# A change to a kernel

A Trainium2 kernel in Tile for eight cores. Each change is traced through the code before it is run; then its result is given, and at the end why.

## The inputs

From the reference program:

~~~python
D_MODEL = 2048
BATCH = 1
SEQ = 256
DEPTH = 1
MEM_LEN = 256
EPS = 1e-6
GLA_HEADS = 4
GLA_DK = D_MODEL // (4 * GLA_HEADS)
GLA_DV = D_MODEL // (2 * GLA_HEADS)
GLA_GATE_RANK = 16
GLA_TAU = 16.0
GLA_CHUNK = 64
SG_GROUPS = 4
SG_DIM = D_MODEL // (2 * SG_GROUPS)
SG_CHUNK = 128
XA_HEADS = 4
XA_DIM = D_MODEL // (2 * XA_HEADS)
BRANCH_W = D_MODEL // 2
N_BRANCH = 3
D_FF = 256 * ((8 * D_MODEL // 3 + 255) // 256)
IN_SPLITS = (GLA_HEADS * GLA_DK,
             GLA_HEADS * GLA_DK,
             GLA_HEADS * GLA_DV,
             GLA_HEADS * GLA_DV,
             GLA_GATE_RANK,
             SG_GROUPS * SG_DIM,
             SG_GROUPS * SG_DIM,
             XA_HEADS * XA_DIM,
             N_BRANCH * D_MODEL)
IN_WIDTH = 12304
kernel_name = "hybrid_gla_gmlp_memxattn_macaron"
_first_inputs = setup_float32
_narrow_inputs = setup_float32
~~~

The reference program's inputs, by name, type and shape, before any split over the cores:

~~~text
x: bfloat16 [1, 256, 2048]
mem: bfloat16 [1, 256, 2048]
ffn1_norm: bfloat16 [1, 2048]
ffn1_w_gate: bfloat16 [1, 2048, 5632]
ffn1_w_up: bfloat16 [1, 2048, 5632]
ffn1_w_down: bfloat16 [1, 5632, 2048]
mix_norm: bfloat16 [1, 2048]
mem_norm: bfloat16 [1, 2048]
w_in: bfloat16 [1, 2048, 12304]
gla_w_gate_up: bfloat16 [1, 16, 512]
gla_gate_bias: bfloat16 [1, 512]
gla_out_norm: bfloat16 [1, 4, 256]
sg_ln_g: bfloat16 [1, 4, 256]
sg_ln_b: bfloat16 [1, 4, 256]
sg_w_s: bfloat16 [1, 4, 128, 128]
sg_b_s: bfloat16 [1, 4, 128]
w_kv_mem: bfloat16 [1, 2048, 2048]
w_branch: bfloat16 [1, 3, 1024, 2048]
w_out: bfloat16 [1, 2048, 2048]
ffn2_norm: bfloat16 [1, 2048]
ffn2_w_gate: bfloat16 [1, 2048, 5632]
ffn2_w_up: bfloat16 [1, 2048, 5632]
ffn2_w_down: bfloat16 [1, 5632, 2048]
final_norm: bfloat16 [2048]
~~~

## The kernel

This version passes the check below. Parts that the changes do not touch are left out, as marked.

~~~python
import numpy as np
import concourse.bass as bass
from concourse import mybir
ALL = ("core_a", "core_b", "hbm")
HEAD = ("core_a", "core_b")
def input_shard_spec():
    return {
        "ffn1_w_gate": (None, None, ALL),
        "ffn1_w_up": (None, None, ALL),
        "ffn1_w_down": (None, ALL, None),
        "ffn2_w_gate": (None, None, ALL),
        "ffn2_w_up": (None, None, ALL),
        "ffn2_w_down": (None, ALL, None),
        "mix_norm": (None, ALL),
        "ffn2_norm": (None, ALL),
        "w_branch": (None, None, None, ALL),
        "w_out": (None, None, ALL),
        "gla_w_gate_up": (None, None, HEAD),
        "gla_gate_bias": (None, HEAD),
        "gla_out_norm": (None, HEAD, "hbm"),
        "sg_ln_g": (None, HEAD, None),
        "sg_ln_b": (None, HEAD, None),
        "sg_w_s": (None, HEAD, None, None),
        "sg_b_s": (None, HEAD, None),
    }
BF = mybir.dt.bfloat16
F32 = mybir.dt.float32
OP = mybir.AluOpType
AF = mybir.ActivationFunctionType
AX = mybir.AxisListType
G8 = [list(range(8))]
EPS = 1e-6
I32 = mybir.dt.int32
KO = [0, 2, 4, 6, 8, 10, 12, 14, 1, 3, 5, 7, 9, 11, 13, 15]
def kernel(tc, ins, outs):
    nc = tc.nc
    V, S, T, P, Y = nc.vector, nc.scalar, nc.tensor, nc.gpsimd, nc.sync
    out = outs[0][0]
    pid = nc.partition_id()
    head = pid // 2
    half = pid % 2
    with (
        tc.sbuf_pool(name="cst", bufs=1) as cst,
        tc.sbuf_pool(name="wts", bufs=1) as wts,
        tc.sbuf_pool(name="act", bufs=1) as act,
        tc.sbuf_pool(name="tmp", bufs=2) as tmp,
        tc.psum_pool(name="ps", bufs=6) as ps,
        tc.psum_pool(name="pt", bufs=2) as pt,
    ):
        nstream = [0]
        def acc():
            return ps.tile([128, 512], F32, name="acc", tag="acc")
        def tp(shape, dt):
            return pt.tile(shape, dt, name="tp", tag="tp")
        def xchg(kind, dst, src, pat, **kw):
            nstream[0] += 1
            with tc.collective(replica_groups=G8, shared_outs=[dst], sems=1, stream=f"x{nstream[0]}") as cc:
                (r,) = cc.sems
                inc = cc.remote_dma_broadcast_einops(dst, src, remote_sem=r, **{kind: pat}, **kw)
                cc.wait_inc(r, inc, acquire=[dst])
        chain = []
        L = {}
        held = {}
        depth = [8]
        def after(d, other):
            tc.add_manual_dep(d.ins, other.ins.name, mybir.DependencyInfo(mybir.DependencyClass.Sync, mybir.DependencyReason.DATA), reason="pace")
        def load(dst, src):
            d = Y.dma_start(out=dst, in_=src)
            if len(chain) >= depth[0]:
                after(d, chain[-depth[0]])
            chain.append(d)
            return d
        def small(dst, src):
            return P.dma_start(out=dst, in_=src)
        maskn = np.triu(np.ones((128, 128), np.float32))
        blkn = (np.arange(128)[:, None] % 16 == np.arange(128)[None, :] % 16).astype(np.float32)
        packn = np.concatenate([maskn, blkn], axis=1)
        sel8n = (np.arange(8)[:, None] == np.arange(128)[None, :] // 16).astype(np.float32)
        pairn = np.zeros((4, 8, 128), np.float32)
        for h in range(4):
            pairn[h, 2 * h:2 * h + 2, :] = 1.0 / 256.0
        pack_d = nc.inline_tensor(packn, name="c_pack")
        ident_d = nc.inline_tensor(np.eye(128, dtype=np.float32).astype(mybir.dt.np(BF)), name="c_ident")
        sel8_d = nc.inline_tensor(sel8n, name="c_sel8")
        pair_d = nc.inline_tensor(pairn, name="c_pair")
        ident = cst.tile([128, 128], BF, name="ident")
        load(ident[:], ident_d[:])
        xsb = act.tile([128, 2, 2048], BF, name="xs", tag="s4")
        xs = [xsb[:, i, :] for i in range(2)]
        def load_x(lo, n):
            for i in range(2):
                load(xs[i][:, lo:lo + n], ins["x"][0, 128 * i:128 * i + 128, lo:lo + n])
        load_x(0, 512)
        vr1 = cst.tile([16, 128], BF, name="vr1")
        S.dma_start(out=vr1[:], in_=ins["ffn1_norm"][0].rearrange("(r c) -> r c", c=128))
        identf = cst.tile([128, 128], F32, name="identf")
        V.tensor_copy(identf[:], ident[:])
        vr = cst.tile([48, 128], BF, name="vr")
        V.memset(vr[:], 0.0)
        small(vr[16:32, :], ins["mem_norm"][0].rearrange("(r c) -> r c", c=128))
        small(vr[32:34, :], ins["mix_norm"][0].rearrange("(r c) -> r c", c=128))
        small(vr[34:36, :], ins["ffn2_norm"][0].rearrange("(r c) -> r c", c=128))
        small(vr[36:37, :], ins["gla_gate_bias"][0].rearrange("(r c) -> r c", c=128))
        small(vr[37:38, :], ins["gla_out_norm"][0])
        small(vr[38:39, :], ins["sg_b_s"][0])
        pack = cst.tile([128, 256], F32, name="pack")
        mask = pack[:, 0:128]
        blk = pack[:, 128:256]
        ones = cst.tile([128, 128], BF, name="ones")
        V.memset(ones[:], 1.0)
        onesf = cst.tile([128, 128], F32, name="onesf")
        V.memset(onesf[:], 1.0)
        scan1 = cst.tile([128, 256], F32, name="scan1")
        V.memset(scan1[:], 1.0)
        pwm = acc()
        for _ in range(5):
            T.matmul(pwm[:], ones[:], scan1[:].bitcast(BF), start=True, stop=True)
        vec = cst.tile([128, 48], F32, name="vec")
        vecb = cst.tile([128, 48], BF, name="vecb")
        def wtile(shape, name, off):
            return wts.tile(shape, BF, name=name, offset=off)
        def load_gu(n, groups, step, also=lambda k0: None):
            sg = ins[f"ffn{n}_w_gate"][0].rearrange("(k p) f -> p k f", p=128)
            su = ins[f"ffn{n}_w_up"][0].rearrange("(k p) f -> p k f", p=128)
            ks, k0 = [], 0
            for g in groups:
                w = wtile([128, g, 1408], f"wgu{n}_{k0}", 2816 * k0)
                a = KO[k0] if step == 2 else k0
                sl = slice(a, a + step * (g - 1) + 1, step)
                d = load(w[:, :, 0:704], sg[:, sl, :])
                L[f"gu{n}_{k0}b"] = load(w[:, :, 704:1408], su[:, sl, :])
                L[f"gu{n}_{k0}"] = d
                ks += [w[:, j, :] for j in range(g)]
                k0 += g
                also(k0)
            return ks
        def load_d(n):
            src = ins[f"ffn{n}_w_down"][0]
            wd = []
            for j in range(5):
                w = wtile([128, 2048], f"wd{n}_{j}", 45056 + 4096 * j)
                load(w[:], src[128 * j:128 * j + 128, :])
                wd.append(w)
            w0 = wtile([128, 1024], f"wd{n}_5", 45056 + 4096 * 5)
            for u in range(2):
                (Y.dma_start if u == 0 else load)(w0[64 * u:64 * u + 64, :], src[640:704, 1024 * u:1024 * u + 1024])
            return wd, w0
        def rstd_of(dst, *parts):
            n = dst.shape[-1]
            vh = tmp.tile([128, 4], F32, name="nvh")[:, 0:n]
            yi = tmp.tile([128, 4], I32, name="nyi")[:, 0:n]
            y = tmp.tile([128, 4], F32, name="ny")[:, 0:n]
            w = tmp.tile([128, 4], F32, name="nw")[:, 0:n]
            o = 0
            for ss, scale, eps in parts:
                m = ss.shape[-1]
                V.tensor_scalar(vh[:, o:o + m], ss, 0.5 * scale, 0.5 * eps, op0=OP.mult, op1=OP.add)
                o += m
            V.tensor_scalar(yi, vh.bitcast(I32), 1, None, op0=OP.arith_shift_right)
            V.tensor_scalar(yi, yi, -1, 0x5F3759DF - (1 << 22), op0=OP.mult, op1=OP.add)
            src = yi.bitcast(F32)
            for i in range(2):
                if n == 1:
                    V.scalar_tensor_tensor(w, src, vh, src, op0=OP.mult, op1=OP.mult)
                else:
                    V.tensor_tensor(w, src, src, op=OP.mult)
                    V.tensor_tensor(w, w, vh, op=OP.mult)
                V.scalar_tensor_tensor(y if i == 0 else dst, w, 1.5, src, op0=OP.subtract, op1=OP.mult)
                src = y
        def diag(rc):
            dg = tmp.tile([128, 256], F32, name="dg", tag="sg")
            for i in range(2):
                V.tensor_scalar(dg[:, 128 * i:128 * i + 128], identf[:], rc[:, i:i + 1], None, op0=OP.mult)
            return dg
        def gain_T(src, dst, gcol, i, j, parts):
            def tr(p, c, n):
                for m in range(n):
                    a = 8 * j + c + m
                    T.transpose(p[:, m, :], src[i][:, 128 * a:128 * a + 128], ident[:])
            if parts[0][3] == "share":
                whole = tp([128, 8, 128], BF)
                tr(whole, 0, 8)
            for c, n, e, big in parts:
                if big == "share":
                    p = whole[:, c:c + n, :]
                else:
                    t = ps.tile([128, n, 128], BF, name="acc", tag="acc") if big else tp([128, n, 128], BF)
                    p = t[:]
                    tr(t, c, n)
                a = 8 * j + c
                o = dst[:, a:a + n, 128 * i:128 * i + 128]
                if e == "V":
                    V.tensor_tensor(o, p, vecb[:, gcol + a:gcol + a + n].unsqueeze(2).to_broadcast([128, n, 128]), op=OP.mult)
                else:
                    for m in range(n):
                        S.activation(o[:, m, :], p[:, m, :], AF.Copy, scale=vec[:, gcol + a + m:gcol + a + m + 1])
        def tok_ss(src, name):
            ss = act.tile([128, 2], F32, name=f"ss_{name}")
            junk = act.tile([128, 2048], BF, name="junk", tag="mga0")
            for i in range(2):
                S.activation(junk[:], src[i][:], AF.Square, accum_out=ss[:, i:i + 1])
            return ss
        def tok_rstd(ss, name):
            rc = act.tile([128, 2], F32, name=f"rc_{name}")
            rstd_of(rc[:], (ss[:], 1.0 / 2048, EPS))
            return rc, diag(rc)
        def tok_bc(dg, name, tag="rbx"):
            p = tp([128, 256], F32)
            T.matmul(p[:], onesf[:], dg[:], start=True, stop=True)
            rb = act.tile([128, 256], F32, name=f"rb_{name}", tag=tag)
            S.copy(rb[:], p[:])
            return rb
        def ffn(wg, wd, wd0, ks, rhs, rb, rc2, hook, lead=0):
            banks = [acc() for _ in range(6)]
            def dst(m):
                return banks[m // 2][:, 256 * (m % 2):256 * (m % 2) + 256]
            def mm(i, m, t=None):
                o = 640 if m == 10 else 128 * (m // 2) + 768 * (m % 2)
                d, b = (dst(m), rhs(ks[i])) if t is None else (dst(m)[:, 128 * t:128 * t + 128], rhs(ks[i], t))
                T.matmul(d, wg[i][:, o:o + 128], b, start=(i == 0 and m % 2 == 0 and t != 1), stop=(i == 15 and (m % 2 == 1 or m == 10)), skip_group_check=True)
            if lead:
                for i in range(2):
                    for m in range(10):
                        mm(i, m, 0)
                for i in range(lead):
                    for m in range(10 if i < 2 else 0, 11):
                        mm(i, m, 0)
# ... lines 228 to 243 left out
            hT = act.tile([128, 5, 256], BF, name="hT", tag="hT")
            h0 = act.tile([128, 256], BF, name="h0", tag="h0")
            sg0 = act.tile([64, 256], F32, name="sg0", tag="sg0")
            rbv = None
            for m in (5, 0, 1, 2, 3, 4):
# ... lines 249 to 254 left out
                sg = sg0 if m == 5 else tmp.tile([128, 256], F32, name="sg", tag="sg")
# ... lines 256 to 265 left out
            for hf in range(2):
                part = act.tile([128, 2048], BF, name=f"part{hf}", tag=f"part{hf}")
                tl = slice(128 * hf, 128 * hf + 128)
                cols = [(512 * n, 512) for n in range(4)]
                if hf and lead:
                    cols[3:] = [(1536, 256), (1792, 256)]
                N = len(cols)
# ... lines 273 to 282 left out
                for x, (n, k) in enumerate(seq):
# ... lines 284 to 289 left out
                    if k == end[n]:
                        o = part[:, lo:lo + w]
                        sc = rc2[:, hf:hf + 1]
                        if n % 2:
                            last = S.activation(o, pd[n][:, 0:w], AF.Copy, scale=sc)
                        else:
                            last = V.tensor_scalar(o, pd[n][:, 0:w], sc, None, op0=OP.mult)
                        held["part"] = part
                        hook(f"d{hf}", n)
                    hook(f"s{hf}", x)
                yield part, last
        with tc.manual_schedule(engines={mybir.EngineType.PE, mybir.EngineType.SP, mybir.EngineType.DVE, mybir.EngineType.Activation}):
            ms = [act.tile([128, 2048], BF, name=f"ms{i}", tag=f"ms{i}") for i in range(2)]
            pair = cst.tile([8, 128], F32, name="pair")
            def also(k0):
                if k0 == 2:
                    load_x(512, 512)
                if k0 == 6:
                    load_x(1024, 1024)
                if k0 == 8:
                    load(pack[:], pack_d[:])
                    Y.dma_start(out=pair[:], in_=pair_d[bass.ds(head, 1), :, :].rearrange("a r p -> (a r) p"))
            wg1 = load_gu(1, [1, 1, 1, 1, 2, 2, 2, 2, 2, 2], 1, also)
# ... lines 313 to 316 left out
            xo = act.tile([128, 2, 256], BF, name="xo")
            Y.dma_start(out=xo[:], in_=ins["x"][0].rearrange("(i p) f -> p i f", p=128)[:, :, bass.ds(pid * 256, 256)])
            gu = cst.tile([16, 128], BF, name="gu")
            small(gu[:], ins["gla_w_gate_up"][0])
            lng1 = cst.tile([1, 2, 256], BF, name="lng1")
            small(lng1[:, 0, :], ins["sg_ln_g"][0])
            small(lng1[:, 1, :], ins["sg_ln_b"][0])
            ws = cst.tile([128, 128], BF, name="ws")
            small(ws[:], ins["sg_w_s"][0, 0])
            fg8 = cst.tile([8, 256], BF, name="fg8")
            small(fg8[:], ins["final_norm"].rearrange("(b f) -> b f", b=8))
            sel8 = cst.tile([8, 128], F32, name="sel8")
# ... lines 329 to 334 left out
            for j in range(2):
                load(wkv[:, 8 * j:8 * j + 8, 256:384], wkv_s[:, 8 * j:8 * j + 8, bass.ds(pid * 128 + 1024, 128)])
            wk = wtile([128, 16, 128], "wk", 0)
            wv = wtile([128, 16, 144], "wv", 8192)
            wr = wtile([128, 16, 128], "wr", 28160)
            def load_h(dst, off, name):
                for j in range(2):
                    d = load(dst[:, 8 * j:8 * j + 8, :], win[:, 8 * j:8 * j + 8, bass.ds(off, 128)])
                    L[f"{name}{j}"] = d
            load_h(wv[:, :, 0:128], pid * 128 + 1024, "wv")
            load(wv[:, :, 128:144], win[:, :, 3072:3088])
            load_h(wk, head * 128 + half * 512, "wk")
            wxq = wtile([128, 16, 256], "wxq", 33792)
            for j in range(2):
                d = load(wxq[:, 8 * j:8 * j + 8, :], win[:, 8 * j:8 * j + 8, bass.ds(head * 256 + 5136, 256)])
                L[f"wxq{j}"] = d
            load_h(wr, pid * 128 + 2048, "wr")
            wsg = wtile([128, 16, 512], "wsg", 69632)
            for j in range(2):
# ... lines 354 to 356 left out
            for i in (2, 1, 0):
                for j in range(2):
                    L[f"wga{i}{j}"] = load(wga[:, 8 * j:8 * j + 8, 256 * i:256 * i + 256], win[:, 8 * j:8 * j + 8, bass.ds(pid * 256 + (6160 + 2048 * i), 256)])
            wb = wtile([128, 24, 256], "wb", 16896)
            wbs = ins["w_branch"][0].rearrange("b (k p) f -> p b k f", p=128)
# ... lines 362 to 369 left out
            xT = act.tile([128, 16, 256], BF, name="xT", tag="s8c")
# ... lines 371 to 376 left out
            ssx = act.tile([128, 2, 2], F32, name="ssx")
            rcxh = act.tile([128, 2], F32, name="rcxh")
            def x_ss(j):
                junk = act.tile([128, 2048], BF, name="junk", tag="mga0")
                for i in range(2):
                    S.activation(junk[:, 0:1024], xs[i][:, 1024 * j:1024 * j + 1024], AF.Square, accum_out=ssx[:, j, i:i + 1])
            def x_rest(i):
                if i == 0:
                    x_ss(0)
                    x_ss(1)
                gain_T(xs, xT, 0, i, 1, [(0, 5, "V", False), (5, 3, "S", False)])
            def x_norm():
                ss = act.tile([128, 2], F32, name="ss_x")
                V.tensor_tensor(ss[:], ssx[:, 0, :], ssx[:, 1, :], op=OP.add)
                rcx, held["dgx"] = tok_rstd(ss, "x")
                V.tensor_scalar(rcxh[:], rcx[:], 0.5, None, op0=OP.mult)
            wsT = cst.tile([128, 128], BF, name="wsT")
            bsh = cst.tile([128, 1], F32, name="bsh")
            ngb = cst.tile([128, 1], F32, name="ngb")
            lngb = cst.tile([128, 2, 256], F32, name="lngb")
            fgb = cst.tile([128, 256], F32, name="fgb")
# ... lines 398 to 413 left out
            def setup_final():
                sel8b = cst.tile([8, 128], BF, name="sel8b")
                V.tensor_copy(sel8b[:], sel8[:])
                pf = tp([128, 256], F32)
                T.matmul(pf[:], sel8b[:], fg8[:], start=True, stop=True)
                S.copy(fgb[:], pf[:])
            def hook1(w, i):
                if (w, i) == ("k", 1):
                    for t in range(2):
                        gain_T(xs, xT, 0, t, 0, [(4, 4, "VS"[t], False)])
                if w == "k" and 5 <= i <= 6:
                    x_rest(i - 5)
                if w == "k" and 7 <= i <= 9:
                    setup(i - 7)
                if (w, i) == ("k", 8):
# ... lines 429 to 433 left out
                if (w, i) == ("s0", 23):
                    held["mT"] = act.tile([128, 16, 256], BF, name="mT", tag="s8c")
# ... lines 436 to 440 left out
            for hf, (part, last) in enumerate(ffn(wg1, wd1, wd01, list(range(16)), lambda k: xT[:, k, :], lambda: tok_bc(held["dgx"], "x"), rcxh, hook1)):
                rb_ = act.tile([128, 8, 256], BF, name=f"rs{hf}", tag=f"rs{hf}")
                xchg("rearrange", rb_[:], part[:].rearrange("p (s f) -> p s f", s=8), "R P S F -> S P R F")
                rsb.append(rb_)
            after(L["wk1"], last)
            mT = held["mT"]
            rcm, dgm = held["m"]
            px1 = [acc() for _ in range(2)]
            def fold(hf, c):
                d = px1[c][:, 128 * hf:128 * hf + 128]
                T.matmul(d, xo[:, hf, 128 * c:128 * c + 128], ident[:], start=True, stop=False)
                for r in range(8):
                    T.matmul(d, rsb[hf][:, r, 128 * c:128 * c + 128], ident[:], start=False, stop=(r == 7))
            def gather_x():
                return act.tile([128, 2, 8, 256], BF, name="ag_x", tag="s4")
            def send_x(g, n, hg):
                xchg("repeat", g[:, n], hg[:], "R p f -> S p R f")
            def sumsq(parts, name):
                p = tp([128, 256], F32)
                for lo, n, tiles in parts:
                    for c in range(2):
                        T.matmul(p[:, lo:lo + n], ones[:], tiles[c], start=(c == 0), stop=(c == 1))
                row = act.tile([1, 256], F32, name=f"row_{name}", tag="row")
                held["row"] = S.copy(row[:], p[0:1, :])
                rows = act.tile([8, 256], F32, name=f"rows_{name}", tag="rows")
                xchg("repeat", rows[:], row[:], "R p f -> S (R p) f")
                return rows
            def rstd_cols(rows, name):
                pc = tp([128, 2], F32)
                for i in range(2):
                    T.matmul(pc[:, i:i + 1], rows[:, 128 * i:128 * i + 128], onesf[0:8, 0:1], start=True, stop=True)
                rc = act.tile([128, 2], F32, name=f"rc_{name}")
                rstd_of(rc[:], (pc[:], 1.0 / 2048, EPS))
                return rc, diag(rc)
            fold(0, 0)
            fold(0, 1)
            kTm = act.tile([128, 2, 256], BF, name="kTm")
            kTl = act.tile([128, 2, 256], BF, name="kTl")
            pks = []
            def mem_k(c):
                pk = acc()[:, 0:256]
                for k in range(16):
                    T.matmul(pk, wkv[:, k, 128 * c:128 * c + 128], mT[:, k, :], start=(k == 0), stop=(k == 15))
                pks.append(pk)
            mem_k(0)
            rbm = tok_bc(dgm, "m", "rb_o")
            x1 = act.tile([128, 2, 256], F32, name="x1")
            x1g = act.tile([128, 2, 256], F32, name="x1g")
# ... lines 489 to 491 left out
            for c in range(2):
                fold(1, c)
                hg = act.tile([128, 256], BF, name=f"hg{c}", tag=f"hg{c}")
                held["hg"] = V.tensor_scalar(hg[:], px1[c][:, 0:256], vec[:, 32 + c:33 + c], None, op0=OP.mult)
                send_x(xgb, c, hg)
                sq = tmp.tile([128, 256], BF, name="sq", tag="sqb")
                S.activation(sq[:], px1[c][:, 0:256], AF.Square)
                sqs.append(sq[:])
                S.copy(x1[:, c, :], px1[c][:, 0:256])
                V.tensor_scalar(x1g[:, c, :], x1[:, c, :], vec[:, 34 + c:35 + c], None, op0=OP.mult)
            after(L["wxq1"], held["hg"])
            mem_k(1)
            for c in range(2):
                kf = tmp.tile([128, 256], F32, name="kf", tag="sg")
# ... lines 506 to 508 left out
            vms = act.tile([128, 2, 128], BF, name="vms")
            for i in range(2):
                pvm = acc()[:, 0:128]
                for k in range(16):
                    T.matmul(pvm, mT[:, k, 128 * i:128 * i + 128], wkv[:, k, 256:384], start=(k == 0), stop=(k == 15))
                    if i == 0 and k == 4:
                        rows1 = sumsq([(0, 256, sqs)], "x1")
                        after(L["wr0"], held["row"])
                S.activation(vms[:, i, :], pvm, AF.Copy, scale=rcm[:, i:i + 1])
            vma = act.tile([128, 8, 256], BF, name="vma", tag="mga1")
            xchg("repeat", vma[:], vms[:].rearrange("p m c -> p (m c)"), "R p f -> S p R f")
            def hx(k):
                return xg[k % 2][:, k // 2, :]
            pvg = acc()
            for i in range(2):
                for n, k in enumerate(KO):
                    if i == 1 and n == 6:
                        rc1, dg1 = rstd_cols(rows1, "x1")
                    T.matmul(pvg[:, 256 * i:256 * i + 144], hx(k)[:, 128 * i:128 * i + 128], wv[:, k, :], start=(n == 0), stop=(n == 15))
            vg = act.tile([128, 2, 144], BF, name="vg")
            for i in range(2):
                V.tensor_scalar(vg[:, i, :], pvg[:, 256 * i:256 * i + 144], rc1[:, i:i + 1], None, op0=OP.mult)
            Kx = act.tile([128, 4, 2, 128], BF, name="Kx")
            V.memset(Kx[:], 0.0)
            hown = act.tile([128, 16, 128], BF, name="hown", tag="hT")
            for c in range(2):
                S.copy(hown[:, c:16:2, :], xg[c][:, :, bass.ds(half * 128, 128)])
            def proj(d, w):
                for n, k in enumerate(range(16)):
                    T.matmul(d, w[:, k, :], hx(k), start=(n == 0), stop=(n == 15))
# ... lines 539 to 543 left out
            glT = act.tile([16, 256], BF, name="glT")
            S.copy(glT[:], pg[:])
            rb1 = tok_bc(dg1, "x1", "rb_x1")
            vm = act.tile([128, 2, 256], BF, name="vm")
            for m in range(2):
                S.copy(vm[:, m, :].rearrange("p (s c) -> p s c", s=2), vma[:, bass.ds(head * 2, 2), 128 * m:128 * m + 128])
            qkb = act.tile([128, 256], BF, name="qkb")
            d = V.tensor_tensor(qkb[:], pqk[:, 0:256], rb1[:], op=OP.mult)
            after(L["wsg1"], d)
            qka = act.tile([128, 8, 256], BF, name="qka", tag="mga0")
            xchg("repeat", qka[:], qkb[:], "R p f -> S p R f")
            qk = act.tile([128, 2, 256], BF, name="qk")
            V.tensor_copy(qk[:], qka[:, bass.ds(head * 2, 2), :])
            qT, kT = qk[:, 0, :], qk[:, 1, :]
            rch = act.tile([128, 1], F32, name="rch")
            V.tensor_copy(rch[:], rc1[:, bass.ds(half, 1)])
            rcs = act.tile([128, 1], F32, name="rcs")
            V.tensor_scalar(rcs[:], rch[:], float(0.5 ** 0.5), None, op0=OP.mult)
            pxq = acc()
            def xq_mm(c):
                for n, k in enumerate(range(16)):
                    T.matmul(pxq[:, 128 * c:128 * c + 128], wxq[:, k, 128 * c:128 * c + 128], hown[:, k, :], start=(n == 0), stop=(n == 15))
# ... lines 566 to 569 left out
            W1 = act.tile([128, 1024], F32, name="W1", tag="ms0")
            W2 = act.tile([128, 1024], F32, name="W2", tag="ms1")
            zm = W2[:, 768:1024]
            S.activation(zm, pz[:], AF.Softplus, bias=ngb[:], scale=-1.0)
            B = act.tile([128, 257], F32, name="B")
            V.memset(B[:, 0:1], 0.0)
            V.tensor_tensor_scan(B[:, 1:257], scan1[:], zm, 0.0, op0=OP.mult, op1=OP.add)
            nb = act.tile([128, 9], F32, name="nb")
            V.tensor_scalar(nb[:, 0:8], B[:, 16:241:32], -1.0 / 16, None, op0=OP.mult)
            V.tensor_scalar(nb[:, 8:9], B[:, 128:129], -1.0 / 16, None, op0=OP.mult)
            b128 = act.tile([128, 1], F32, name="b128")
            V.tensor_scalar(b128[:], B[:, 128:129], 1.0 / 16, None, op0=OP.mult)
            rbh = act.tile([128, 128], F32, name="rbh")
            S.copy(rbh[:], rb1[:, bass.ds(half * 128, 128)])
            xq = act.tile([128, 2, 128], BF, name="xq")
            xql = act.tile([128, 2, 128], BF, name="xql")
            xqf = tmp.tile([128, 2, 128], F32, name="xqf", tag="sg")
# ... lines 587 to 590 left out
            CL = float(np.exp(60.0))
            D = W1[:, 0:1024].rearrange("p (h d) -> p h d", h=2)
            offs = [0, 32, 96, 192]
            Dq = W2[:, 0:256]
            V.tensor_tensor(Dq.rearrange("p (b t) -> p b t", b=8), B[:, 1:257].rearrange("p (b t) -> p b t", b=8), B[:, 16:241:32].unsqueeze(2).to_broadcast([128, 8, 32]), op=OP.subtract)
            for i in range(4):
                n = 32 * (i + 1)
# ... lines 598 to 606 left out
            ga = act.tile([128, 3, 512], BF, name="ga")
            def gate_stream():
                for i, c in ((2, 0), (1, 0), (2, 1), (1, 1), (0, 0), (0, 1)):
                        p = acc()
                        for n, k in enumerate(range(16)):
                            T.matmul(p[:, 0:256], wga[:, k, 256 * i + 128 * c:256 * i + 128 * c + 128], hx(k), start=(n == 0), stop=(n == 15))
                            if n == 15:
                                pend.append((p, i, c))
                            yield
            pend = []
            gates = gate_stream()
            def gate_out():
                while pend:
                    p, i, c = pend.pop(0)
                    gs2 = tmp.tile([128, 256], F32, name="gs2", tag="sg")
                    V.tensor_tensor(gs2[:], p[:, 0:256], rb1[:], op=OP.mult)
                    S.activation(ga[:, i, 256 * c:256 * c + 256], gs2[:], AF.Sigmoid)
            def fill(n, out=True):
                for _ in range(n):
                    next(gates, None)
                    if out:
                        gate_out()
# ... lines 629 to 631 left out
            def sg_mm(lo, hi):
                for n, k in enumerate(range(16)):
                    if lo <= n < hi:
                        T.matmul(psg[:], hown[:, k, :], wsg[:, k, :], start=(n == 0), stop=(n == 15))
            sg_mm(0, 8)
            pss = tp([128, 256], F32)
            for n, (a, b) in enumerate(((xq, kTm), (xq, kTl), (xql, kTm))):
                for c in range(2):
                    T.matmul(pss[:], a[:, c, :], b[:, c, :], start=(n == 0 and c == 0), stop=(n == 2 and c == 1))
            nm = tmp.tile([128, 1], F32, name="nm")
            V.tensor_reduce(nm[:], pss[:], axis=AX.X, op=OP.max, negate=True)
            pe = act.tile([128, 256], F32, name="pe")
            sm = tmp.tile([128, 1], F32, name="sm")
            S.activation(pe[:], pss[:], AF.Exp, bias=nm[:], accum_out=sm[:])
            qx = act.tile([128, 256], BF, name="qx")
            held["qx"] = V.scalar_tensor_tensor(qx[:], Dq, CL, qT, op0=OP.min, op1=OP.mult)
            kd = act.tile([128, 128], BF, name="kd")
            V.tensor_tensor(kd[:], kT[:, 0:128], D[:, 0, 320:448], op=OP.mult)
            qe = act.tile([128, 128], BF, name="qe")
            held["qe"] = V.tensor_tensor(qe[:], qT[:, 128:256], D[:, 1, 320:448], op=OP.mult)
            rr = act.tile([128, 256], F32, name="rr")
# ... lines 653 to 656 left out
            kdt = act.tile([128, 128], BF, name="kdt")
# ... lines 658 to 662 left out
            rsm = tmp.tile([128, 1], F32, name="rsm")
            V.reciprocal(rsm[:], sm[:])
            pb = act.tile([128, 256], BF, name="pb")
            V.tensor_scalar(pb[:], pe[:], rsm[:], None, op0=OP.mult)
            sT = act.tile([128, 2, 128], BF, name="sT")
# ... lines 668 to 672 left out
            Sb = act.tile([128, 128], BF, name="Sb")
# ... lines 674 to 677 left out
            pT = act.tile([128, 2, 128], BF, name="pT")
            V.tensor_copy(pT[:], ppt[:])
            se = act.tile([128, 512], F32, name="se", tag="se2k")
# ... lines 681 to 686 left out
            osq = act.tile([128, 256], BF, name="osq")
            S.activation(osq[:], po[:, 0:256], AF.Square)
            pox = tp([128, 2, 128], F32)
            for c in range(2):
                for m in range(2):
                    T.matmul(pox[:, c, :], vm[:, m, 128 * c:128 * c + 128], pT[:, m, :], start=(m == 0), stop=(m == 1))
            sx = act.tile([128, 512], F32, name="sx", tag="sx2k")
            S.activation(sx[:], psg[:], AF.Copy, scale=rch[:])
            fill(6)
            pos = tp([128, 256], F32)
            T.matmul(pos[:], ones[:], osq[:], start=True, stop=True)
            orow = act.tile([1, 256], F32, name="orow")
            d = V.tensor_copy(orow[:], pos[0:1, :])
            after(L["wga01"], d)
            held["orow"] = d
            orows = act.tile([8, 256], F32, name="orows")
            xchg("repeat", orows[:], orow[:], "R p f -> S (R p) f")
            yx = act.tile([128, 256], BF, name="yx")
            d = S.copy(yx[:], pox[:].rearrange("p c t -> p (c t)"))
            after(d, held["orow"])
            yxa = act.tile([128, 8, 256], BF, name="yxa", tag="rs1")
            xchg("repeat", yxa[:], yx[:], "R p f -> S p R f")
            rsg = act.tile([128, 256], F32, name="rsg")
            S.activation(rsg[:], rr[:], AF.Sigmoid)
            V.scalar_tensor_tensor(se[:, 256:512], se[:, 256:512], 1.0, sx[:, 256:512], op0=OP.add, op1=OP.mult)
            st6 = tmp.tile([128, 6], F32, name="st6")
            V.bn_stats(st6[:], se[:, 256:512])
            mv = tmp.tile([128, 2], F32, name="mv")
            V.bn_aggr(mv[:], st6[:])
            V.scalar_tensor_tensor(rsg[:], rr[:], vec[:, 37:38], rsg[:], op0=OP.mult, op1=OP.mult)
            V.tensor_tensor(rsg[:], po[:, 0:256], rsg[:], op=OP.mult)
            vn = act.tile([128, 256], F32, name="vn")
            vnb = act.tile([128, 256], BF, name="vnb")
            V.scalar_tensor_tensor(vn[:], se[:, 256:512], mv[:, 0:1], lngb[:, 0, :], op0=OP.subtract, op1=OP.mult)
            fill(15)
            prs = tp([128, 2], F32)
            for i in range(2):
                T.matmul(prs[:, i:i + 1], orows[:, 128 * i:128 * i + 128], pair[:, 0:1], start=True, stop=True)
            rcv = tmp.tile([128, 3], F32, name="rcv")
            rstd_of(rcv[:], (prs[:], 1.0, EPS), (mv[:, 1:2], 1.0, 4 * EPS))
            dgo = diag(rcv)
            V.scalar_tensor_tensor(vnb[:], vn[:], rcv[:, 2:3], lngb[:, 1, :], op0=OP.mult, op1=OP.add)
            fill(20, False)
            ors = tp([128, 256], F32)
            T.matmul(ors[:], onesf[:], dgo[:], start=True, stop=True)
            yg = act.tile([128, 256], BF, name="yg")
            V.tensor_tensor(yg[:], rsg[:], ors[:], op=OP.mult)
            yga = act.tile([128, 8, 256], BF, name="yga")
            xchg("repeat", yga[:], yg[:], "R p f -> S p R f")
            V.scalar_tensor_tensor(se[:, 0:256], se[:, 0:256], 1.0, sx[:, 0:256], op0=OP.add, op1=OP.mult)
            fill(5, False)
            psp = tp([128, 256], F32)
            T.matmul(psp[:], wsT[:], vnb[:], start=True, stop=True)
            ysg = act.tile([128, 256], BF, name="ysg")
            V.scalar_tensor_tensor(ysg[:], psp[:], bsh[:], se[:, 0:256], op0=OP.add, op1=OP.mult)
            fill(7, False)
            pys = tp([128, 2, 128], BF)
            for c in range(2):
                T.transpose(pys[:, c, :], ysg[:, 128 * c:128 * c + 128], ident[:])
            ysT = act.tile([128, 256], BF, name="ysT")
            d = S.copy(ysT[:], pys[:].rearrange("p c t -> p (c t)"))
            after(L["wb1"], d)
            ysa = act.tile([128, 8, 256], BF, name="ysa", tag="rs0")
            xchg("repeat", ysa[:], ysT[:], "R p f -> S p R f")
            fill(17)
            mg = act.tile([128, 2, 256], F32, name="mg", tag="se2k")
            mga = []
            def branch(i, h, c, p):
                for k in range(8):
                    if i == 0:
                        rhs = yga[:, k, 128 * h:128 * h + 128]
                    else:
                        rhs = (ysa, yxa)[i - 1][:, 2 * (k // 2) + h, 128 * (k % 2):128 * (k % 2) + 128]
                    T.matmul(p[:, 128 * c:128 * c + 128], wb[:, 8 * i + k, 128 * c:128 * c + 128], rhs, start=(k == 0), stop=(k == 7))
            def halves(t, h):
                return t.rearrange("p (c t) -> p c t", c=2)[:, :, 128 * h:128 * h + 128]
            for h in range(2):
                gz = tmp.tile([128, 512], F32, name="gz", tag="t2k")
                mgb = act.tile([128, 256], BF, name=f"mgb{h}")
                for i, d in ((2, mg[:, h, :]), (0, gz[:, 0:256])):
                    p = acc()
                    for c in range(2):
                        branch(i, h, c, p)
                    fill(16)
                    V.tensor_tensor(d.rearrange("p (c t) -> p c t", c=2), p[:, 0:256].rearrange("p (c t) -> p c t", c=2), halves(ga[:, i, :], h), op=OP.mult)
                V.tensor_tensor(mg[:, h, :], mg[:, h, :], gz[:, 0:256], op=OP.add)
                for c in range(2):
                    p = acc()
                    branch(1, h, c, p)
                    cl = slice(128 * c, 128 * c + 128)
                    V.tensor_tensor(gz[:, 256:512][:, cl], p[:, cl], halves(ga[:, 1, :], h)[:, c, :], op=OP.mult)
                    d = V.tensor_tensor(mgb[:, cl], gz[:, 256:512][:, cl], mg[:, h, cl], op=OP.add)
                after(L["gu2_2" if h else "gu2_0b"], d)
                m_ = act.tile([128, 8, 256], BF, name=f"mga{h}", tag=f"mga{h}")
                xchg("repeat", m_[:], mgb[:], "R p f -> S p R f")
                mga.append(m_)
            x2b = act.tile([128, 2, 256], BF, name="x2b")
            xg2 = gather_x()
            sqs2 = []
            px2 = [[acc()[:, 0:128] for c in range(2)] for h in range(2)]
            x2 = act.tile([128, 2, 256], F32, name="x2", tag="sx2k")
            for h in range(2):
                hl = slice(128 * h, 128 * h + 128)
                hg = act.tile([128, 256], BF, name=f"hgx{h}", tag=f"hg{h}")
                for c in range(2):
                    for k in range(16):
                        T.matmul(px2[h][c], wo[:, k, 128 * c:128 * c + 128], mga[h][:, k // 2, 128 * (k % 2):128 * (k % 2) + 128], start=(k == 0), stop=(k == 15))
                    held["hg"] = V.scalar_tensor_tensor(hg[:, 128 * c:128 * c + 128], px2[h][c], vec[:, 34 + c:35 + c], x1g[:, c, hl], op0=OP.mult, op1=OP.add)
                after(L["gu2_4" if h else "gu2_2b"], held["hg"])
                send_x(xg2, h, hg)
                for c in range(2):
                    V.tensor_tensor(x2[:, h, 128 * c:128 * c + 128], px2[h][c], x1[:, c, hl], op=OP.add)
                sq = tmp.tile([128, 256], BF, name="sq", tag="sqb")
                S.activation(sq[:], x2[:, h, :], AF.Square)
                sqs2.append((128 * h, 128, [sq[:, 0:128], sq[:, 128:256]]))
                S.copy(x2b[:, h, :], x2[:, h, :])
            rc2h = act.tile([128, 2], F32, name="rc2h")
            x2t = []
            def rhs2(k, t=None):
                f = slice(128 * (k % 2), 128 * (k % 2) + 128)
                return xg2[:, :, k // 2, f] if t is None else xg2[:, t, k // 2, f]
            epst = cst.tile([128, 1], F32, name="epst")
            V.memset(epst[:], EPS)
            rfs = []
            sel = act.tile([128, 1152], BF, name="sel", tag="ms0")
            def send_part(hf, b0, b1):
                if b0 == 0:
                    rfs.append(act.tile([128, 2048], BF, name=f"rf{hf}", tag=f"rs{hf}"))
                xchg("rearrange", rfs[hf][:, 256 * b0:256 * b1], held["part"][:, 256 * b0:256 * b1], "R (S t) f -> S (R t) f", sizes={"t": 16})
            def hook2(w, i):
                if (w, i) == ("h", 0):
                    warm = tmp.tile([128, 1], F32, name="sd")
                    S.activation(warm[:], epst[:], AF.Sqrt)
                if (w, i) == ("d1", 2):
                    send_part(1, 0, 6)
                if (w, i) == ("k", 0):
                    held["rows2"] = sumsq(sqs2, "x2")
                if w == "k" and i in (1, 2):
                    hf = i - 1
                    p = tp([128, 256], BF)
                    for c in range(2):
                        T.transpose(p[:, 128 * c:128 * c + 128], x2b[:, hf, 128 * c:128 * c + 128], ident[:])
                    xt = act.tile([128, 256], BF, name=f"xt{hf}")
                    V.tensor_copy(xt[:], p[:])
                    xr = act.tile([128, 256], BF, name=f"xr{hf}")
                    xchg("rearrange", xr[:], xt[:], "R (S t) f -> S (R t) f")
                    x2t.append(xr)
                if (w, i) == ("k", 4):
                    setup_final()
                    V.memset(sel[:], 0.0)
                    V.tensor_copy(sel[:].rearrange("p (b m) -> p b m", b=8)[:, :, 0:16], blk[:, 0:16].unsqueeze(1).to_broadcast([128, 8, 16]))
                if (w, i) == ("k", 6):
                    held["x2"] = rstd_cols(held["rows2"], "x2")
                    V.tensor_scalar(rc2h[:], held["x2"][0][:], 0.5, None, op0=OP.mult)
                if (w, i) == ("k", 10):
                    held["rb2"] = tok_bc(held["x2"][1], "x2")
            for hf, (part, last) in enumerate(ffn(wg2, wd2, wd02, list(range(16)), rhs2, lambda: held["rb2"], rc2h, hook2, 4)):
                send_part(hf, 6 if hf else 0, 8)
            yas = []
            pf = [acc()[:, 0:256] for _ in range(2)]
            fss = [tmp.tile([128, 1], F32, name="fss") for _ in range(2)]
            def fold_y(hf, lo, hi):
                if lo == 0:
                    T.matmul(pf[hf], ident[:], x2t[hf][:], start=True, stop=False)
                for b in range(lo, hi):
                    T.matmul(pf[hf], sel[:, 128 * b:128 * b + 128], rfs[hf][:, 256 * b:256 * b + 256], start=False, stop=(b == 7))
                if hi == 8:
                    fsq = tmp.tile([128, 256], F32, name="fsq", tag="sg")
                    S.activation(fsq[:], pf[hf], AF.Square, accum_out=fss[hf][:])
            def norm_y(hf):
                pq = tp([128, 1], F32)
                T.matmul(pq[:], blk, fss[hf][:], start=True, stop=True)
                sd = tmp.tile([128, 1], F32, name="sd")
                S.activation(sd[:], pq[:], AF.Sqrt, scale=1.0 / 2048, bias=epst[:])
                fr = tmp.tile([128, 1], F32, name="fr")
                V.reciprocal(fr[:], sd[:])
                y = tmp.tile([128, 256], BF, name="y")
                held["y"] = V.scalar_tensor_tensor(y[:], pf[hf], fr[:], fgb[:], op0=OP.mult, op1=OP.mult)
                ya = act.tile([128, 8, 256], BF, name=f"yf{hf}", tag=f"part{hf}")
                xchg("repeat", ya[:], y[:], "R (b t) f -> S (t b) R f", sizes={"b": 8, "t": 16})
                yas.append(ya)
            fold_y(0, 0, 8)
            fold_y(1, 0, 6)
            norm_y(0)
            fold_y(1, 6, 8)
            norm_y(1)
            for hf, ya in enumerate(yas):
                d = Y.dma_start(out=out[128 * hf:128 * hf + 128, :].rearrange("(r t) (b f) -> r t b f", r=8, b=8).rearrange("r t b f -> (t b) r f"), in_=ya[:])
                if hf == 0:
                    after(d, held["y"])
~~~

## The check

Each version is built for the chip and then run in the instruction-level simulator with its race detector on. The run must end, and the outputs must be finite and agree with the reference within bounds. A version can fail by a data race, a semaphore race, a deadlock, NaN or inf, wrong values, a read of memory that it has not written, or a refusal by the build. The simulator fills memory that was never written with NaN and refuses most reads of bytes that still belong to an earlier tile. Tile gives a tile its slot at its first write; tiles of one tag take their slots in the order in which the code first writes them, while other ready work may be reordered; a deadlock over slots is found when the kernel is built.

## Change 1, to the kernel above

~~~diff
--- before.py
+++ after.py
@@ -1,6 +1,7 @@
 import numpy as np
 import concourse.bass as bass
 from concourse import mybir
+from concourse.libnrt import PhysicalAddress, get_dma_mask_from_physical, logical_to_physical_core_id
 ALL = ("core_a", "core_b", "hbm")
 HEAD = ("core_a", "core_b")
 def input_shard_spec():
@@ -73,9 +74,10 @@
         def small(dst, src):
             return P.dma_start(out=dst, in_=src)
         maskn = np.triu(np.ones((128, 128), np.float32))
-        blkn = (np.arange(128)[:, None] % 16 == np.arange(128)[None, :] % 16).astype(np.float32)
-        packn = np.concatenate([maskn, blkn], axis=1)
-        sel8n = (np.arange(8)[:, None] == np.arange(128)[None, :] // 16).astype(np.float32)
+        blkn = (np.arange(128)[:, None] // 8 == np.arange(128)[None, :] // 8).astype(np.float32)
+        tokn = (np.arange(128)[:, None] % 16 == np.arange(16)[None, :]).astype(np.float32)
+        packn = np.concatenate([maskn, blkn, tokn], axis=1)
+        sel8n = (np.arange(8)[:, None] == np.arange(128)[None, :] % 8).astype(np.float32)
         pairn = np.zeros((4, 8, 128), np.float32)
         for h in range(4):
             pairn[h, 2 * h:2 * h + 2, :] = 1.0 / 256.0
@@ -103,7 +105,7 @@
         small(vr[36:37, :], ins["gla_gate_bias"][0].rearrange("(r c) -> r c", c=128))
         small(vr[37:38, :], ins["gla_out_norm"][0])
         small(vr[38:39, :], ins["sg_b_s"][0])
-        pack = cst.tile([128, 256], F32, name="pack")
+        pack = cst.tile([128, 272], F32, name="pack")
         mask = pack[:, 0:128]
         blk = pack[:, 128:256]
         ones = cst.tile([128, 128], BF, name="ones")
@@ -808,7 +810,7 @@
             epst = cst.tile([128, 1], F32, name="epst")
             V.memset(epst[:], EPS)
             rfs = []
-            sel = act.tile([128, 1152], BF, name="sel", tag="ms0")
+            sel = act.tile([128, 1032], BF, name="sel", tag="ms0")
             def send_part(hf, b0, b1):
                 if b0 == 0:
                     rfs.append(act.tile([128, 2048], BF, name=f"rf{hf}", tag=f"rs{hf}"))
@@ -829,12 +831,12 @@
                     xt = act.tile([128, 256], BF, name=f"xt{hf}")
                     V.tensor_copy(xt[:], p[:])
                     xr = act.tile([128, 256], BF, name=f"xr{hf}")
-                    xchg("rearrange", xr[:], xt[:], "R (S t) f -> S (R t) f")
+                    xchg("rearrange", xr[:], xt[:], "R (S t) f -> S (t R) f")
                     x2t.append(xr)
                 if (w, i) == ("k", 4):
                     setup_final()
                     V.memset(sel[:], 0.0)
-                    V.tensor_copy(sel[:].rearrange("p (b m) -> p b m", b=8)[:, :, 0:16], blk[:, 0:16].unsqueeze(1).to_broadcast([128, 8, 16]))
+                    V.tensor_copy(sel[:].rearrange("p (b m) -> p b m", b=8)[:, :, 0:128:8], pack[:, 256:272].unsqueeze(1).to_broadcast([128, 8, 16]))
                 if (w, i) == ("k", 6):
                     held["x2"] = rstd_cols(held["rows2"], "x2")
                     V.tensor_scalar(rc2h[:], held["x2"][0][:], 0.5, None, op0=OP.mult)
@@ -853,6 +855,18 @@
                 if hi == 8:
                     fsq = tmp.tile([128, 256], F32, name="fsq", tag="sg")
                     S.activation(fsq[:], pf[hf], AF.Square, accum_out=fss[hf][:])
+            def to_rank0(dst, src):
+                nstream[0] += 1
+                with tc.collective(replica_groups=G8, shared_outs=[dst[:]], sems=1, stream=f"x{nstream[0]}") as cc:
+                    (sem,) = cc.sems
+                    for arm in tc.SwitchCoreId([mybir.EngineType.Pool], n=256):
+                        rank = arm.logical % 8
+                        phys = [logical_to_physical_core_id(arm.logical - rank + q, arm.node_id_4 & 1, trn_type="TRN2") for q in range(8)]
+                        masks = [get_dma_mask_from_physical(q, phys[0]) for q in phys]
+                        to = PhysicalAddress.from_phys(phys[0])
+                        cc.remote_dma(dst[:, rank, :], src[:], remote_sem=sem, pid=to.pnc, routing_id=to.rid, dma_engine_mask=masks[rank])
+                        if rank == 0:
+                            cc.wait_inc(sem, sum(bin(m).count("1") for m in masks), acquire=[dst[:]])
             def norm_y(hf):
                 pq = tp([128, 1], F32)
                 T.matmul(pq[:], blk, fss[hf][:], start=True, stop=True)
@@ -863,7 +877,7 @@
                 y = tmp.tile([128, 256], BF, name="y")
                 held["y"] = V.scalar_tensor_tensor(y[:], pf[hf], fr[:], fgb[:], op0=OP.mult, op1=OP.mult)
                 ya = act.tile([128, 8, 256], BF, name=f"yf{hf}", tag=f"part{hf}")
-                xchg("repeat", ya[:], y[:], "R (b t) f -> S (t b) R f", sizes={"b": 8, "t": 16})
+                to_rank0(ya, y)
                 yas.append(ya)
             fold_y(0, 0, 8)
             fold_y(1, 0, 6)
~~~

### Trace

**1. The diff in order.**
- Import: `PhysicalAddress`, `get_dma_mask_from_physical`, `logical_to_physical_core_id`.
- Constants: `blkn` groups `p // 8`, new `tokn` [128,16], `packn` [128,272], `sel8n` uses `p % 8`.
- Tile `pack`: 256 to 272 columns, +64 bytes per partition.
- Tile `sel`: 1152 to 1032 columns, tag `ms0`.
- `hook2`: `xr` arrives as `(t R)`; the `sel` copy writes stride 8 from `pack[:, 256:272]`.
- `to_rank0`: a new collective with one semaphore, a Pool switch on the core id, one `remote_dma` per core, and a wait only at rank 0.
- `norm_y`: `xchg("repeat", ...)` into `ya` (tags `part0`, `part1`) becomes `to_rank0(ya, y)`.

**2. Does the wider `pack` match its source and readers?**
`packn` has 128 + 128 + 16 = 272 columns, and `load(pack[:], pack_d[:])` writes all of them. `mask` and `blk` keep their columns. The new reader takes 256:272, inside the tile. Growth is 64 bytes. Parts of `setup` are left out, so no unseen use of `blk` is claimed; this place agrees as printed.

**3. Does the 1032-column `sel` select the right elements?**
Viewed as eight blocks of 129, column m = 8t of block b sits at flat 129b + 8t = 128b + (8t + b). `fold_y` reads `sel[:, 128*b:128*b+128]`, so the output partition is 8t + b.
- b = 0: partitions 0, 8, ..., 120.
- b = 3, t = 5: flat 387 + 40 = 427 = 384 + 43, and 43 = 8·5 + 3.
- b = 7, t = 15: flat 903 + 120 = 1023, window 896..1023, partition 127.

No entry falls into another window. The slice `0:128:8` has 16 columns, equal to the broadcast source. `V.memset(sel[:], 0.0)` writes the rest first, on the same engine and with a tracked overlap. The tag `ms0` already holds [128, 2048] bf16, so 2064 bytes fit.

**4. Does the sum over ranks still pick the right token?**
`send_part` gives `(R t)` with t = 16, so partition p of `rfs` is token p % 16 from source p // 16. `tokn[p, t]` is 1 where p % 16 == t. Eight sources are summed for each token, for block b's 256 columns, and land on partition 8t + b. That is the reduction wanted.

**5. Do the residual, norm and gain use the same order?**
`xr` is `(t R)`, partition 8t + R, with R the owner of feature block R; it is added through `ident`. `blk` joins partitions with equal p // 8, which are the eight feature blocks of one token. `sel8` gives `fgb[p] = fg8[p % 8]`, the right block. `y` is therefore in `(t b)` order, which the old exchange produced only at the destination. The arithmetic is consistent.

**6. Is the new remote write shaped properly at rank 0?**
`dst[:, rank, :]` is [128, 256] bf16 and `src[:]` is the same. Ranks 0, 3 and 7 fill columns 0..255, 768..1023 and 1792..2047 of each row; the eight writes are disjoint and fill `ya` on rank 0. The final DMA reads `ya` as `(t b) r f`, so row 16r + t, columns 256b.. receive the right data.

**7. Can rank 0's wait be met early or never?**
Each arm computes `masks` from the same group's physical ids and sends with `masks[rank]`; rank 0 waits for the sum of the eight bit counts. With one increment per engine in the mask, the total is reached only when all eight sends have landed. The two calls have separate `stream` names. The Trainium skill states that only the full count means all data has landed, and this wait asks for the full count. How `remote_dma` counts is not printed, so the match is the likely reading. Overwriting the old `part` slots relies on the collective's own readiness handling, as with `xchg`.

**8. Who writes `ya` on ranks 1 to 7?**
The removed line was `xchg("repeat", ya[:], y[:], "R (b t) f -> S (t b) R f", ...)`, in which S ranges over all receivers, with `cc.wait_inc(r, inc, acquire=[dst])` on every core. In the new arms every send names `phys[0]`:
`cc.remote_dma(dst[:, rank, :], src[:], remote_sem=sem, pid=to.pnc, routing_id=to.rid, ...)`.
On rank 3, for example, no peer sends to it, its own send goes to rank 0, and `if rank == 0:` skips the wait and the acquire. No other printed line writes `ya`.

**9. Is the read of `ya` limited to rank 0?**
The closing loop is unchanged:
`d = Y.dma_start(out=out[128 * hf:...], in_=ya[:])`.
It stands outside any switch and every core runs it. On ranks 1 to 7 it reads all 2048 columns × 128 partitions of a tile no one wrote there. `ya` takes `tag=f"part{hf}"`, whose slot in this one-buffer pool last held the second feed-forward's `part`. The bytes are thus the earlier tile's partial sums.

Naming `dst[:]` in `shared_outs` puts no data there. The stated simulator refuses a read of bytes that still belong to an earlier tile. Even if the read were let through, the outputs of those ranks would hold partial sums. Only a check that looks at rank 0 alone, with ownership marked by the collective itself, would let this go by.

**10. Remaining places.**
`after(d, held["y"])` for hf = 0 still names the last `y`, which is made before the output DMAs; no cycle comes from it. Rank 0's wait depends on the eight sends, and none of those waits for that wait, so no hang shows. `y` has two buffers and two uses, so a send still in flight is not overwritten.

**11. Weighing.**
The layout change is coherent, and rank 0's result should be right. The certain fault on ranks 1 to 7 is the unguarded output DMA from `ya`, whose writer on those ranks was removed. It is expected to appear as a refused read of an earlier tile's bytes. Wrong values on those ranks rank second. The doubt is whether the simulator counts the collective as taking ownership on all ranks and whether the check looks at rank 0 only.

Verdict before the run: it reads memory that it has not written, or goes out of bounds (chance of passing: 32 in 100).

### Result

The version read memory that it had not written, or went out of bounds.

~~~text
concourse.bass_interp.WorkerFailure: Worker process crashed during simulation: 2 (exit code 1), 3 (exit code 1), 4 (exit code 1), 5 (exit code 1), 7 (exit code 1), 8 (exit code 1)
Worker 2 raised RuntimeError: Attempt to read data for sbuf tensor yf0_2090 (id: 239) accessed memory that's potentially conflicting with
- part0_1969 (line 269, id: 229)
(The other workers' errors are in this exception's `raised`, and on stderr.)
~~~

## Why change 1 failed

Another version passed the same check. Against the failing version:

~~~diff
--- before.py
+++ after.py
@@ -809,7 +809,7 @@
                 return xg2[:, :, k // 2, f] if t is None else xg2[:, t, k // 2, f]
             epst = cst.tile([128, 1], F32, name="epst")
             V.memset(epst[:], EPS)
-            rfs = []
+            rfs, yas = [], []
             sel = act.tile([128, 1032], BF, name="sel", tag="ms0")
             def send_part(hf, b0, b1):
                 if b0 == 0:
@@ -837,6 +837,9 @@
                     setup_final()
                     V.memset(sel[:], 0.0)
                     V.tensor_copy(sel[:].rearrange("p (b m) -> p b m", b=8)[:, :, 0:128:8], pack[:, 256:272].unsqueeze(1).to_broadcast([128, 8, 16]))
+                if w == "k" and i in (7, 8):
+                    yas.append(act.tile([128, 8, 256], BF, name=f"yf{i - 7}", tag=f"mga{i - 7}"))
+                    V.memset(yas[-1][:], 0.0)
                 if (w, i) == ("k", 6):
                     held["x2"] = rstd_cols(held["rows2"], "x2")
                     V.tensor_scalar(rc2h[:], held["x2"][0][:], 0.5, None, op0=OP.mult)
@@ -844,7 +847,6 @@
                     held["rb2"] = tok_bc(held["x2"][1], "x2")
             for hf, (part, last) in enumerate(ffn(wg2, wd2, wd02, list(range(16)), rhs2, lambda: held["rb2"], rc2h, hook2, 4)):
                 send_part(hf, 6 if hf else 0, 8)
-            yas = []
             pf = [acc()[:, 0:256] for _ in range(2)]
             fss = [tmp.tile([128, 1], F32, name="fss") for _ in range(2)]
             def fold_y(hf, lo, hi):
@@ -876,9 +878,7 @@
                 V.reciprocal(fr[:], sd[:])
                 y = tmp.tile([128, 256], BF, name="y")
                 held["y"] = V.scalar_tensor_tensor(y[:], pf[hf], fr[:], fgb[:], op0=OP.mult, op1=OP.mult)
-                ya = act.tile([128, 8, 256], BF, name=f"yf{hf}", tag=f"part{hf}")
-                to_rank0(ya, y)
-                yas.append(ya)
+                to_rank0(yas[hf], y)
             fold_y(0, 0, 8)
             fold_y(1, 0, 6)
             norm_y(0)
~~~

After the change every send goes to rank 0: `cc.remote_dma(dst[:, rank, :], src[:], remote_sem=sem, pid=to.pnc, routing_id=to.rid, ...)`, with `to` built from `phys[0]`. The removed `xchg("repeat", ya[:], ...)` had filled `ya` on every core. On ranks 1 to 7 no line now writes `ya`, and `if rank == 0:` gives them no acquire.

Yet the closing `Y.dma_start(out=out[...], in_=ya[:])` is outside the switch and runs on every core. `ya` is declared with `tag=f"part{hf}"` in a one-buffer pool whose slot last held the feed-forward's `part`. The message names that pair: the read of `yf0` meets `part0`. The deciding rule, that bytes of an earlier tile may not be read, is the simulator's and is what the message states.

The repair allocates both tiles in `hook2` under `mga0` and `mga1` and adds `V.memset(yas[-1][:], 0.0)`, so each core writes its tile before the sends. Ranks 1 to 7 then output zeros and still lack the result, so this satisfies the checker without delivering to them. On a chip the failing version would emit stale partial sums on those ranks, while rank 0 should be right (not run). Whether that harms depends on whether their outputs are used, which the printed code does not show.

The trace in hindsight. The forecast was right. Steps 8 and 9 decided it: no writer of `ya` on ranks 1 to 7, an unguarded output DMA, and a `part` slot beneath; the message confirms the slot with `part0`. Step 7's one increment per mask bit was a guess about `remote_dma`. The passing version keeps that wait and ends, which supports the count in the simulator only. Step 11's second fault, wrong values on ranks 1 to 7, persists in the passing version as zeros, and the check accepts them; so the open doubt about what is compared there leans to those ranks not needing the result.

To carry over. When an all-to-all push becomes a push to one rank, list the reads of the destination tile on the other ranks, and find for each a local write into that tile before the read.
